# A change to a kernel

A Trainium2 kernel in Tile. Each change is traced through the code before it is run; then its result is given, and at the end why.

## The reference

~~~python
import jax, jax.numpy as jnp
from jax import lax
import numpy as np
D_MODEL = 2048
BATCH = 1
SEQ = 1024
DEPTH = 1
MIX_W = D_MODEL
ATT_W = MIX_W // 2
HEAD_DIM = 128
N_ATT_HEADS = ATT_W // HEAD_DIM
CONV_W = MIX_W // 4
CONV_TAPS = 3
POOL_W = MIX_W - ATT_W - CONV_W
POOL_WINDOWS = (2, 4, 8, 16)
POOL_GROUP = POOL_W // len(POOL_WINDOWS)
Q_BLOCK = 128
LN_EPS = 1e-5
DEEPNORM_ALPHA = (2 * DEPTH) ** 0.25
DEEPNORM_BETA = (8 * DEPTH) ** -0.25
IN_WIDTHS = (ATT_W, ATT_W, ATT_W, ATT_W, N_ATT_HEADS,
             CONV_W, CONV_W, CONV_W, CONV_W, POOL_W, POOL_W)
IN_W = sum(IN_WIDTHS)
IN_SPLITS = tuple(sum(IN_WIDTHS[:i + 1]) for i in range(len(IN_WIDTHS) - 1))
kernel_name = "hybrid_fox_shortconv_pool_deepnorm"
def layer_norm(x, g, b):
    x32 = x.astype(jnp.float32)
    mu = jnp.mean(x32, axis=-1, keepdims=True)
    var = jnp.mean(jnp.square(x32 - mu), axis=-1, keepdims=True)
    return ((x32 - mu) * lax.rsqrt(var + LN_EPS) * g + b).astype(x.dtype)
def forgetting_attention(q, k, v, fg_logit, b_f):
    b, s, h, dh = q.shape
    nb = s // Q_BLOCK
    log_f = jax.nn.log_sigmoid(fg_logit.astype(jnp.float32) + b_f.astype(jnp.float32))
    cum = jnp.cumsum(log_f, axis=1)
    cum_k = jnp.transpose(cum, (0, 2, 1))
    q_blocks = q.reshape(b, nb, Q_BLOCK, h, dh).transpose(1, 0, 2, 3, 4)
    c_blocks = cum.reshape(b, nb, Q_BLOCK, h).transpose(1, 0, 3, 2)
    k_pos = jnp.arange(s)
    scale = HEAD_DIM ** -0.5
    def block(args):
        qb, cb, i = args
        logits = jnp.einsum('bqhd,bkhd->bhqk', qb, k).astype(jnp.float32) * scale
        logits = logits + cb[..., None] - cum_k[:, :, None, :]
        q_pos = i * Q_BLOCK + jnp.arange(Q_BLOCK)
        causal = k_pos[None, :] <= q_pos[:, None]
        logits = jnp.where(causal, logits, -jnp.inf)
        p = jax.nn.softmax(logits, axis=-1).astype(v.dtype)
        return jnp.einsum('bhqk,bkhd->bqhd', p, v)
    out = lax.map(block, (q_blocks, c_blocks, jnp.arange(nb)))
    return out.transpose(1, 0, 2, 3, 4).reshape(b, s, h * dh)
def short_conv_mixer(gate_b, gate_c, h, conv_w):
    s = h.shape[1]
    u = gate_c * h
    up = jnp.pad(u, ((0, 0), (CONV_TAPS - 1, 0), (0, 0)))
    y = conv_w[0] * up[:, 0:s]
    for j in range(1, CONV_TAPS):
        y = y + conv_w[j] * up[:, j:j + s]
    return gate_b * y
def multiscale_pool_mixer(u, pool_w, pool_scale):
    s = u.shape[1]
    u32 = u.astype(jnp.float32)
    cs = jnp.pad(jnp.cumsum(u32, axis=1), ((0, 0), (1, 0), (0, 0)))
    t1 = jnp.arange(1, s + 1, dtype=jnp.float32)
    outs = []
    for g, w in enumerate(POOL_WINDOWS):
        sl = slice(g * POOL_GROUP, (g + 1) * POOL_GROUP)
        csg = cs[:, :, sl]
        lagged = jnp.pad(csg[:, :s - w + 1], ((0, 0), (w - 1, 0), (0, 0)))
        count = jnp.minimum(t1, float(w))
        mean = (csg[:, 1:] - lagged) / count[None, :, None]
        z = (mean - u32[:, :, sl]).astype(u.dtype)
        outs.append(jnp.einsum('bsc,cd->bsd', z, pool_w[g]))
    return jnp.concatenate(outs, axis=-1) * pool_scale
def setup_inputs(seed: int = 0) -> dict:
    key = jax.random.key(seed)
    ks = jax.random.split(key, 10)
    x = jax.random.normal(ks[0], (BATCH, SEQ, D_MODEL), jnp.float32)
    w_in = jax.random.normal(ks[1], (DEPTH, D_MODEL, IN_W), jnp.float32) * D_MODEL ** -0.5
    b_f = jax.random.uniform(ks[2], (DEPTH, N_ATT_HEADS), jnp.float32, 1.0, 4.0)
    conv_w = jax.random.normal(ks[3], (DEPTH, CONV_TAPS, CONV_W), jnp.float32) * CONV_TAPS ** -0.5
    pool_w = jax.random.normal(ks[4], (DEPTH, len(POOL_WINDOWS), POOL_GROUP, POOL_GROUP),
                               jnp.float32) * POOL_GROUP ** -0.5
    pool_scale = 1.0 + 0.1 * jax.random.normal(ks[5], (DEPTH, POOL_W), jnp.float32)
    w_out = jax.random.normal(ks[6], (DEPTH, MIX_W, D_MODEL), jnp.float32) * (
        MIX_W ** -0.5 * DEEPNORM_BETA)
    ln_g = 1.0 + 0.1 * jax.random.normal(ks[7], (DEPTH, D_MODEL), jnp.float32)
    ln_b = 0.02 * jax.random.normal(ks[8], (DEPTH, D_MODEL), jnp.float32)
    return {"x": x, "w_in": w_in, "b_f": b_f, "conv_w": conv_w, "pool_w": pool_w,
            "pool_scale": pool_scale, "w_out": w_out, "ln_g": ln_g, "ln_b": ln_b}
def reference(x, w_in, b_f, conv_w, pool_w, pool_scale, w_out, ln_g, ln_b):
    b, s, _ = x.shape
    for l in range(DEPTH):
        proj = jnp.einsum('bsd,de->bse', x, w_in[l])
        (q, k, v, g_att, fg, c_b, c_c, c_h, g_conv, p_u, g_pool) = jnp.split(
            proj, IN_SPLITS, axis=-1)
        heads = (b, s, N_ATT_HEADS, HEAD_DIM)
        y_att = forgetting_attention(q.reshape(heads), k.reshape(heads), v.reshape(heads),
                                     fg, b_f[l]) * jax.nn.silu(g_att)
        y_conv = short_conv_mixer(c_b, c_c, c_h, conv_w[l]) * jax.nn.silu(g_conv)
        y_pool = multiscale_pool_mixer(p_u, pool_w[l], pool_scale[l]) * jax.nn.silu(g_pool)
        y = jnp.concatenate([y_att, y_conv, y_pool], axis=-1)
        y = jnp.einsum('bse,ed->bsd', y, w_out[l])
        x = layer_norm(DEEPNORM_ALPHA * x + y, ln_g[l], ln_b[l])
    return x
_drawn_inputs = setup_inputs
def setup_inputs(seed=0):
    import zlib
    import numpy as np
    out = dict(_drawn_inputs(seed))
    spreads = {}
    factors = {'pool_scale': 4.361, 'ln_b': 2.873}
    for name, (base, spread) in spreads.items():
        noise = np.random.default_rng([zlib.crc32(name.encode()), seed]).standard_normal(out[name].shape)
        drawn = base * np.exp(spread * noise) if base else spread * noise
        out[name] = __import__('jax').numpy.asarray(drawn.astype(out[name].dtype))
    for name, factor in factors.items():
        out[name] = (out[name] * factor).astype(out[name].dtype)
    return out
~~~

## The kernel

This version passes the check below. Parts that the changes do not touch are left out, as marked.

~~~python
from collections import deque
from contextlib import ExitStack
import concourse.bass as bass
import concourse.tile as tile
from concourse import mybir
from concourse._compat import with_exitstack
from concourse.masks import make_identity
F32 = mybir.dt.float32
F32R = mybir.dt.float32r
AF = mybir.ActivationFunctionType
ALU = mybir.AluOpType
AX = mybir.AxisListType
P = 128
D = 2048
S = 1024
KT = D // P
NH = 8
NST = S // P
H = S // 2
WINDOWS = (2, 4, 8, 16)
LN_EPS = 1e-5
ALPHA = 2.0 ** 0.25
SCALE = 128.0 ** -0.5
MASKED = -3.0e38
KH = KT // 2
N_PAIRS = 28
WARM_UP = 8
EARLY = 8
AHEAD = 12
ALWAYS = {"xa": (4, 8), "xb": (4, 8), "xc": (4, 8), "wr": (2, 4), "wh": (4, 3)}
FIRST = {"w1": (4, 9), "c": (4, 4), "h1": (4, 4), "xd": (4, 8)}
ROWS = {"pc": (4, 7), "qk": (4, 4)}
SECOND = {"v": (4, 3), "t": (2, 11), "m": (2, 5), "pt": (4, 3)}
THIRD = {"ys": (4, 5), "gb": (4, 4), "st": (2, 6), "wx": (4, 2)}
def pair_roles():
    conv = [[("conv", g), ("gate", g)] for g in range(4)]
    pool = [("pool", g) for g in range(4)]
    between = conv + [pool[:2], pool[2:3], pool[3:], []]
    return [role for h in range(NH) for role in [("vg", h), ("qk", h)] + between[h]]
@with_exitstack
def layer(ctx: ExitStack, tc: tile.TileContext, xt, x, wp, wf, b_f, conv_w, pool_w, pool_scale,
          w_out, ln_g, ln_b, out):
    nc = tc.nc
    const = ctx.enter_context(tc.tile_pool(name="const", bufs=1))
    ps = ctx.enter_context(tc.tile_pool(name="ps", bufs=1, space=bass.MemoryType.PSUM))
    dr = ctx.enter_context(tc.tile_pool(name="dr", bufs=1, space=bass.MemoryType.DRAM))
    n_names = [0]
    def nm(s):
        n_names[0] += 1
        return f"{s}_{n_names[0]}"
    pools, bufs, open_pools = {}, {}, []
    def enter(name, tags):
        pool = tc.tile_pool(name=name, bufs=1, reuse_waits="tile")
        open_pools.append(pool)
        entered = pool.__enter__()
        for tag, (_, n) in tags.items():
            pools[tag], bufs[tag] = entered, n
        return entered
    def leave():
        open_pools.pop().__exit__(None, None, None)
    def tile_of(shape, dtype, name, tag):
        return pools[tag].tile(shape, dtype, tag=tag, bufs=bufs[tag], name=nm(name))
    def f4(name, tag):
        return tile_of([P, S], F32, name, tag)
    def hl(name, tag):
        return tile_of([P, 2, H], F32R, name, tag)
    def half(name, tag):
        return tile_of([P, H], F32, name, tag)
    enter("always", ALWAYS)
    enter("first", FIRST)
    def bank(tag):
        return ps.tile([P, 512], F32, tag=tag, bufs=4, name=nm(tag))
    def split(hi, lo, src):
        nc.scalar.copy(hi, src)
        nc.vector.tensor_tensor(lo, src, hi.bitcast(F32), ALU.subtract)
    def split_tile(t, src):
        split(t[:, 0], t[:, 1], src)
    def mm3(acc, wh, wl, xh, xl, start, stop, **more):
        nc.tensor.matmul(acc, wh, xh, start=start, stop=False, **more)
        nc.tensor.matmul(acc, wh, xl, start=False, stop=False, **more)
        nc.tensor.matmul(acc, wl, xh, start=False, stop=stop, **more)
    ident = const.tile([P, P], F32, tag="ident", name="ident")
    make_identity(nc, ident)
    mask = const.tile([P, P], F32, tag="mask", name="mask")
    nc.gpsimd.memset(mask, 0.0)
    nc.gpsimd.affine_select(out=mask, in_=mask, compare_op=ALU.is_ge, fill=MASKED, base=0,
                            pattern=[[1, P]], channel_multiplier=-1)
    inv_count = const.tile([P, 16], F32, tag="invc", name="inv_count")
    for i in range(16):
        nc.gpsimd.memset(inv_count[:, i : i + 1], 1.0 / (i + 1))
    warm = bank("aux")
    zeros = half("zeros", "wr")[:, :P]
# ... lines 93 to 96 left out
    bf_sb = const.tile([P, NH], F32, tag="bf", name="bf_sb")
    cw_sb = const.tile([P, 4, 3], F32, tag="cw", name="cw_sb")
    psc_sb = const.tile([P, 4], F32, tag="psc", name="psc_sb")
    y_dram = dr.tile([KT, 2, P, H], F32, tag="yd", name="y_dram")
    a_dram = dr.tile([N_PAIRS, P, S], F32, tag="ad", name="a_dram")
    b_dram = dr.tile([N_PAIRS, P, S], F32, tag="bd", name="b_dram")
    t_dram = dr.tile([N_PAIRS, P, S], F32, tag="td", name="t_dram")
    s4_dram = dr.tile([KH, P, H], F32, tag="s4d", name="s4_dram")
    sy_dram = dr.tile([4, KH, P, H], F32, tag="syd", name="sy_dram")
    o_dram = dr.tile([2, 4, KH, P, H], F32, tag="od", name="o_dram")
    m_dram = dr.tile([NH * 4, H], F32, tag="md", name="m_dram")
    side = deque()
    ticks = [0]
    def at(slot, step):
        while len(side) <= slot:
            side.append([])
        side[slot].append(step)
    def tick():
        ticks[0] += 1
        if ticks[0] % 3 == 0 and side:
            for step in side.popleft():
                step()
    stream = deque()
    ready = deque()
    plan = deque()
    ahead, n_split = [2], [0]
    def fill():
        while plan and len(stream) < 2:
            raw = half("wr", "wr")
            nc.sync.dma_start(raw, plan.popleft())
            stream.append(raw)
    def next_w():
        fill()
        while stream and len(ready) < ahead[0]:
            n_split[0] += 1
            t = hl("wh", "wx" if n_split[0] % 5 < ahead[0] - 2 else "wh")
            split_tile(t, stream.popleft())
            ready.append((t[:, 0], t[:, 1]))
            fill()
        return ready.popleft()
    xs = {}
    def take(name, k, tag):
        xs[name, k] = hl("x" + name, tag)
        return xs[name, k]
    early_x = {}
    def load_early(k):
        w, wh = f4("we", "w1"), tile_of([P, S], F32R, "weh", "h1")
        r01 = early_x[k] = f4("xrow", "c")
        raw = r01[:, :H]
        wl = tile_of([P, S], F32R, "wel", "h1")
        cuts = [0, 128, 512] if k == 0 else [0, 512]
        for c0, c1 in zip(cuts, cuts[1:]):
            nc.sync.dma_start(raw[:, c0:c1], xt[k, :, c0:c1])
        per = 2 if k == 0 else EARLY
        w3, wp3 = w.rearrange("p (a c) -> p a c", a=EARLY), wp[:EARLY, 0, :, k * P : k * P + P]
        for a in range(0, EARLY, per):
            nc.sync.dma_start(w3[:, a : a + per], wp3[a : a + per].rearrange("a p c -> p a c"))
        split_tile(take("11", k, "xa"), raw)
        for a in range(0, EARLY, per):
            cs = slice(a * P, (a + per) * P)
            split(wh[:, cs], wl[:, cs], w[:, cs])
        return wh, wl
    def load_sums(k):
        r01, r23 = early_x.pop(k), f4("xrow", "w1")
        raw, r3, r1, r2 = r01[:, :H], r01[:, H:], r23[:, :H], r23[:, H:]
        nc.sync.dma_start(r1, xt[k, :, H:])
        nc.sync.dma_start(r2, xt[KH + k, :, H:])
        nc.vector.tensor_tensor(r3, raw, r1, ALU.subtract)
        nc.vector.tensor_tensor(r1, r1, r2, ALU.add)
        nc.vector.tensor_tensor(r2, r1, raw, ALU.subtract)
        for name, tag, r in (("s2", "xb", r2), ("s1", "xc", r1), ("s3", "xd", r3)):
            split_tile(take(name, k, tag), r)
    class Pair:
        def __init__(self, p):
            self.p = p
            self.raw = {}
            self.ca = None
        def load(self, *blocks):
            for i in blocks:
                t = f4("wb", "w1")
                nc.sync.dma_start(t, wp[self.p, i])
                self.raw[i] = t
        def mix(self):
            r = self.raw
            self.t3 = f4("t3", "w1")
            nc.gpsimd.tensor_tensor(self.t3, r[3], r[1], ALU.subtract)
            nc.vector.tensor_tensor(r[1], r[1], r[0], ALU.subtract)
            nc.vector.tensor_tensor(r[3], r[3], r[1], ALU.subtract)
        def mix_last(self):
            r = self.raw
            nc.gpsimd.tensor_tensor(r[2], r[2], r[3], ALU.subtract)
        def store_mixed(self):
            nc.sync.dma_start(t_dram[self.p], self.raw[2])
        def early(self, acc):
            t = half("early", "wh")
            nc.scalar.copy(t, acc)
            nc.sync.dma_start(a_dram[self.p, :, :H], t)
        def products(self):
            def start():
                self.ca = f4("ca", "c")
                if self.p < AHEAD:
                    nc.sync.dma_start(self.ca[:, :H], a_dram[self.p, :, :H])
            def p6():
                if self.ca is None:
                    start()
                self.b = bank("aux")
                return self.b
            def after_p6():
                self.u2 = half("u2", "wh")
                nc.vector.tensor_tensor(self.u2, self.b, self.ca[:, :H], ALU.add)
            def p5():
                self.c = bank("acc")
                return self.c
            def after_p5():
                self.cb = f4("cb", "c")
                nc.vector.tensor_tensor(self.cb[:, :H], self.c, self.u2, ALU.add)
            def after_p7():
                nc.vector.tensor_tensor(self.ca[:, H:], self.b, self.ca[:, :H], ALU.add)
                nc.vector.tensor_tensor(self.cb[:, H:], self.c, self.ca[:, H:], ALU.add)
                nc.sync.dma_start(a_dram[self.p], self.ca)
                nc.sync.dma_start(b_dram[self.p], self.cb)
            yield self, lambda: self.raw[3], "s2", p6, after_p6
            yield self, lambda: self.raw[1], "s1", p5, after_p5
            yield self, lambda: self.t3, "s3", lambda: self.b, after_p7
        def first_product(self):
            def p1():
                self.a = bank("acc")
                return self.a
            def after_p1():
                if self.p < AHEAD:
                    return self.early(self.a)
                self.ca = f4("ca", "c")
                nc.scalar.copy(self.ca[:, :H], self.a)
            return self, lambda: self.raw[0], "11", p1, after_p1
    def operand(src):
        t = [tile_of([P, S], F32R, "wop", "h1") for _ in range(2)]
        split(t[0], t[1], src)
        return t
    def multiply(parts, name, acc):
        wh, wl = parts
        more = name == "s3"
        for k in range(KH):
            ws, xk = slice(k * P, k * P + P), xs[name, k]
            mm3(acc, wh[:, ws], wl[:, ws], xk[:, 0], xk[:, 1], not more and k == 0, k == KH - 1,
                skip_group_check=more)
    fw = const.tile([P, KT, 2, NH], F32R, tag="fw", name="fw")
    fgt = const.tile([P, NST, 2 * NH], F32, tag="fgt", name="fgt")
    def gate_sums(name, k0):
        acc = bank("aux")[: 2 * NH]
        for k in range(KH):
            w = fw[:, k0 + k].rearrange("p a b -> p (a b)")
            x = xs[name, k]
            nc.tensor.matmul(acc, w, x[:, 0], start=k == 0, stop=False)
            nc.tensor.matmul(acc, w, x[:, 1], start=False, stop=k == KH - 1)
        flat = half("gs", "wh")[: 2 * NH]
        nc.scalar.copy(flat, acc)
        return flat
    def turned_sums(flat):
        turned = bank("aux")[:, : 8 * NH].rearrange("p (a b) -> p a b", a=4)
        for st in range(4):
            nc.tensor.transpose(turned[:, st], flat[:, st * P : st * P + P], ident[: 2 * NH, : 2 * NH])
        return turned
    def make_s4(k):
        r21, r22, r11, r12 = (half("xr", "wr") for _ in range(4))
        for r, e, h in ((r21, k, 1), (r22, KH + k, 1), (r11, k, 0), (r12, KH + k, 0)):
            nc.sync.dma_start(r, xt[e, :, h * H : h * H + H])
        nc.vector.tensor_tensor(r21, r21, r22, ALU.add)
        nc.vector.tensor_tensor(r21, r21, r11, ALU.subtract)
        nc.vector.tensor_tensor(r12, r12, r21, ALU.subtract)
        nc.sync.dma_start(s4_dram[k], r12)
    class OutBlocks:
        def __init__(self, i, k):
            self.i, self.k = i, k
        def load(self):
            i, k = self.i, self.k
            self.t = [half("wo", tag) for tag in ("wr", "wr", "wr", "wh")]
            for t, e, c in zip(self.t, (KH + k, KH + k, k, k), (0, 1, 0, 1)):
                nc.sync.dma_start(t, w_out[e, :, i * S + c * H : i * S + c * H + H])
        def mix(self):
            b11, b12, b21, b22 = self.t
            t3 = half("wo", "wh")
            nc.gpsimd.tensor_tensor(t3, b22, b12, ALU.subtract)
            nc.gpsimd.tensor_tensor(b12, b12, b11, ALU.subtract)
            nc.gpsimd.tensor_tensor(b22, b22, b12, ALU.subtract)
            nc.gpsimd.tensor_tensor(b21, b21, b22, ALU.subtract)
            self.t = b12, b22, t3, b21
        def store(self):
            for j, t in enumerate(self.t):
                nc.sync.dma_start(o_dram[self.i, j, self.k], t)
    pairs = [Pair(p) for p in range(N_PAIRS)]
    banks = [bank("acc") for _ in range(4)] + [bank("aux") for _ in range(4)]
    for k in range(KH):
        wh, wl = load_early(k)
        for a in range(EARLY):
            ws, x11 = slice(a * P, a * P + P), xs["11", k]
            mm3(banks[a], wh[:, ws], wl[:, ws], x11[:, 0], x11[:, 1], k == 0, k == KH - 1)
        if k:
            load_sums(k - 1)
    for p in pairs[EARLY:AHEAD]:
        p.load(0)
    load_sums(KH - 1)
    for a in range(EARLY):
        pairs[a].early(banks[a])
    fraw = half("fraw", "wr")[:, : KT * NH].rearrange("p (a b) -> p a b", b=NH)
    nc.sync.dma_start(fraw, wf)
    split(fw[:, :, 0], fw[:, :, 1], fraw)
    nc.sync.dma_start(bf_sb, b_f.partition_broadcast(P))
    nc.sync.dma_start(cw_sb, conv_w)
    nc.sync.dma_start(psc_sb, pool_scale)
    def replace(name, tag, src):
        for k in range(KH):
            t = take(name, k, tag)
            r = half("xr", "wr")
            nc.sync.dma_start(r, src[k])
            split_tile(t, r)
    LATER = (("12", 2), ("22", None), ("s4", 3))
    def plan_product(p, j):
        i = LATER[j][1]
        src = t_dram[p] if i is None else wp[p, i]
        for c in range(2):
            plan.append(src[:, c * H : c * H + H])
    groups = [(0, 1)] + [(p,) for p in range(2, N_PAIRS - 2)] + [(N_PAIRS - 2, N_PAIRS - 1)]
    for group in groups:
        for j in range(3):
            for p in group:
                plan_product(p, j)
    order = [p for both in zip(pairs[:AHEAD], pairs[AHEAD:]) for p in both] + pairs[2 * AHEAD :]
    place = {p.p: n for n, p in enumerate(order)}
    def in_order():
        for p in pairs[EARLY:AHEAD]:
            yield p.first_product()
        for p in order[:-2]:
            if p.p >= AHEAD:
                yield p.first_product()
            yield from p.products()
        for p in order[-2:]:
            yield p.first_product()
        yield from (step for both in zip(*(p.products() for p in order[-2:])) for step in both)
    def load_place(n):
        order[n].load(0, 1, 3, 2)
    def beside(p, name):
        if name == "11" and p < AHEAD:
            if p == EARLY:
                load_place(0)
            if p == AHEAD - 2:
                load_place(1)
            if p == AHEAD - 1:
                order[0].mix()
                order[0].mix_last()
            return
        n = place[p]
        if name == ("s2" if p < AHEAD else "11") and n + 1 < N_PAIRS:
            order[n + 1].mix()
            order[n + 1].mix_last()
        if name == "s2" and n < N_PAIRS - 2:
            pairs[p].store_mixed()
            if n - 1 in outs:
                outs[n - 1].store()
            if n in outs:
                outs[n].load()
        if name == "s1":
            if n in outs:
                outs[n].mix()
            if n in gate_sums_at:
                env["sums"] = gate_sums(gate_sums_at[n], 0)
        if name == "s3":
            if n + 2 < N_PAIRS:
                load_place(n + 2)
            if 3 <= n < 7:
                make_s4(2 * n - 6)
                make_s4(2 * n - 5)
            if n == 2:
                nc.vector.tensor_copy(fgt[:, :4], turned_sums(env["sums"]))
            if n == 3:
                nc.vector.tensor_tensor(fgt[:, 4:], fgt[:, :4], turned_sums(env["sums"]), ALU.subtract)
        if (n, name) == (N_PAIRS - 1, "11"):
            replace("12", "xa", xt[KH:, :, :H])
        if (n, name) == (N_PAIRS - 1, "s2"):
            for q in order[-2:]:
                q.store_mixed()
            replace("22", "xb", xt[KH:, :, H:])
        if (n, name) == (N_PAIRS - 1, "s1"):
            replace("s4", "xc", s4_dram)
            for q in (0, 1):
                t = half("c11", "wr")
                nc.sync.dma_start(t, a_dram[q, :, :H])
                banks_set.append(preset(t))
    def preset(block):
        acc = bank("acc")
        nc.scalar.copy(acc, block)
        return acc
    banks_set = deque()
    env, gate_sums_at = {}, {2: "11", 3: "s3"}
    outs = {7 + n: OutBlocks(n % 2, n // 2) for n in range(2 * KH)}
    def first_pass():
        ahead_of = in_order()
        step = next(ahead_of)
        parts = operand(step[1]())
        while step:
            after_it = next(ahead_of, None)
            parts_after = None
            p, _, name, bank_of, follow = step
            if after_it and (p.p, name) != (AHEAD - 1, "11"):
                parts_after = operand(after_it[1]())
            multiply(parts, name, bank_of())
            follow()
            beside(p.p, name)
            if after_it and parts_after is None:
                parts_after = operand(after_it[1]())
            step, parts = after_it, parts_after
    first_pass()
    leave()
    enter("rows", ROWS)
    small = enter("second", SECOND)
    def gate_logits(n):
        env = {}
        def sums():
            env["flat"] = gate_sums(("12", "22")[n], KH)
        def turn():
            ns = slice(n * 4, n * 4 + 4)
            nc.vector.tensor_tensor(fgt[:, ns], turned_sums(env["flat"]), fgt[:, ns], ALU.add)
        return sums, turn
    gate_tmp = half("gatetmp", "t")
    fgz, az, lf, before, t2, poly = (
        gate_tmp[:, i * NST * NH : (i + 1) * NST * NH].rearrange("p (a b) -> p a b", b=NH) for i in range(6))
    sums_of = half("sumsof", "t")
    tri, ones = sums_of[:, :P], sums_of[:, P : 2 * P]
    nc.vector.memset(ones, 1.0)
    nc.gpsimd.memset(tri, 1.0)
    nc.gpsimd.affine_select(out=tri, in_=tri, compare_op=ALU.is_ge, fill=0.0, base=0,
                            pattern=[[1, P]], channel_multiplier=-1)
    def gate_bias():
        nc.vector.tensor_tensor(fgz, fgt[:, :, :NH], fgt[:, :, NH:], ALU.add)
        for st in range(NST):
            nc.gpsimd.tensor_tensor(fgz[:, st], fgz[:, st], bf_sb, ALU.add)
    def log_gates():
        nc.scalar.activation(az, fgz, AF.Abs)
        nc.scalar.activation(az, az, AF.Exp, scale=-1.0)
        nc.vector.tensor_scalar(t2, az, 2.0, None, ALU.add)
        nc.vector.reciprocal(t2, t2)
        nc.vector.tensor_tensor(az, az, t2, ALU.mult)
        nc.vector.tensor_tensor(t2, az, az, ALU.mult)
        nc.vector.tensor_scalar(poly, t2, 1.0 / 17, None, ALU.mult)
        for k in (15, 13, 11, 9, 7, 5, 3):
            nc.vector.scalar_tensor_tensor(poly, poly, 1.0 / k, t2, ALU.add, ALU.mult)
        nc.vector.scalar_tensor_tensor(poly, poly, 1.0, az, ALU.add, ALU.mult)
        nc.vector.tensor_scalar(lf, fgz, 0.0, None, ALU.min)
        nc.vector.scalar_tensor_tensor(lf, poly, -2.0, lf, ALU.mult, ALU.add)
        nc.vector.memset(before[:, 0], 0.0)
        for st in range(1, NST):
            nc.vector.tensor_tensor(before[:, st], before[:, st - 1], lf[:, st - 1], ALU.add)
    ncum = const.tile([P, NH, NST], F32, tag="ncum", name="ncum")
    def sum_gates():
        acc = bank("aux")[:, : NST * NH]
        nc.tensor.matmul(acc, tri, lf.rearrange("p a b -> p (a b)"), start=True, stop=False)
        nc.tensor.matmul(acc, ones, before.rearrange("p a b -> p (a b)"), start=False, stop=True)
        nc.vector.tensor_scalar(ncum, acc.rearrange("p (a b) -> p b a", b=NH), -1.0, None, ALU.mult)
    for n, slot in ((0, 3), (1, 7)):
        sums, turn = gate_logits(n)
# ... lines 456 to 460 left out
    def load_pair(p):
        ca, cb = f4("pa", "pc"), f4("pb", "pc")
        nc.sync.dma_start(ca, a_dram[p])
        nc.sync.dma_start(cb, b_dram[p])
        arrived[p] = ca, cb
    def block_of(p, j):
        ca, cb = arrived[p]
        return (ca[:, :H], ca[:, H:], cb[:, :H])[j]
    def second(p, j, acc, then):
        name = LATER[j][0]
        for c in range(2):
# ... lines 472 to 478 left out
            if c == 0:
                then()
        at(0, lambda: take_block(p, j, acc))
    def silu(g):
        nc.scalar.activation(g, g, AF.Silu)
        return g
    def store_y(e, y, n):
        nc.sync.dma_start(y_dram[e, n], y[:, n * H : n * H + H])
    def split_qk(part, scale=None):
        th = hl("qk", "qk")
        if scale is None:
            split(th[:, 0], th[:, 1], part)
        else:
            nc.scalar.activation(th[:, 0], part, AF.Copy, scale=scale)
            nc.vector.scalar_tensor_tensor(th[:, 1], part, scale, th[:, 0].bitcast(F32), ALU.mult, ALU.subtract)
        return th
    def attention(h, qs, ks, vt, gate):
        t, pt, v, o, top, down, total = {}, {}, {}, {}, {}, {}, {}
        def turn_v(n):
            def go():
                acc, th = bank("aux"), hl("v", "v")
                for a in range(4):
                    c = (n * 4 + a) * P
                    nc.tensor.transpose(acc[:, a * P : a * P + P], vt[:, c : c + P], ident)
                split(th[:, 0], th[:, 1], acc)
                v[n] = th
            return go
        def first(n, j):
            return max(0, j - 4 * n) * P
        def scores(n, j):
            def go():
# ... lines 510 to 512 left out
                if cw < c0:
                    nc.gpsimd.memset(tj[:, cw:c0], 0.0)
                acc = bank("aux")
                js = slice(j % 4 * P, j % 4 * P + P)
                kj = ks[j // 4]
                mm3(acc[:, cw:], kj[:, 0, js], kj[:, 1, js], qs[n][:, 0, cw:], qs[n][:, 1, cw:], True, True)
                ck = ncum[:, h, j : j + 1]
                plain = c0
# ... lines 521 to 528 left out
        def fold(kept, n, j, op, eng):
            c0 = first(n, j)
            if j == 1:
                kept[n] = half("m", "m")
                if c0:
                    eng.tensor_copy(kept[n][:, :c0], t[n, 0][:, :c0])
            prev = t[n, 0] if j == 1 else kept[n]
            eng.tensor_tensor(kept[n][:, c0:], prev[:, c0:], t[n, j][:, c0:], op)
        def fold_max(n, j, acc, ck, plain):
            c0 = first(n, j)
            if j == 1:
                top[n] = half("m", "m")
                if c0:
                    nc.vector.tensor_copy(top[n][:, :c0], t[n, 0][:, :c0])
            prev, m = t[n, 0] if j == 1 else top[n], top[n]
            if c0 < plain:
                nc.vector.tensor_tensor(m[:, c0:plain], prev[:, c0:plain], t[n, j][:, c0:plain], ALU.max)
            if plain < H:
                nc.vector.scalar_tensor_tensor(m[:, plain:], acc[:, plain:], ck, prev[:, plain:], ALU.add, ALU.max)
        def across(m, op):
            turned = half("mt", "m")
            part = small.tile([P, 16], F32, tag="part", bufs=2, name=nm("part"))
            quads = small.tile([32, 4, 16], F32, tag="quads", bufs=2, name=nm("quads"))
            w = small.tile([32, 32], F32, tag="w32", bufs=2, name=nm("w32"))
            nc.gpsimd.memset(w, 0.0)
            nc.vector.transpose(turned, m)
            nc.vector.tensor_reduce(part, turned.rearrange("p (b k) -> p b k", k=32), AX.X, op)
            for a in range(4):
                nc.scalar.copy(quads[:, a], part[a * 32 : a * 32 + 32])
            nc.vector.tensor_reduce(w[:, :16], quads.rearrange("p a b -> p b a"), AX.X, op, negate=op == ALU.max)
            return w
        def to_all(w, r):
            turned = small.tile([32, 32], F32, tag="w32t", bufs=2, name=nm("w32t"))
            nc.vector.transpose(turned, w)
            nc.sync.dma_start(m_dram[r].rearrange("(b p) -> b p", p=32), turned[:16])
            spread = half("mb", "m")
            nc.sync.dma_start(spread, m_dram[r].partition_broadcast(P))
            return spread
        def find_top(n):
            def go():
                down[n] = to_all(across(top[n], ALU.max), h * 4 + n)
            return go
        def shift(n, j):
            def go():
                tj, c0 = t[n, j], first(n, j)
                tc.keep_in_program_order(nc.vector.tensor_tensor(tj[:, c0:], tj[:, c0:], down[n][:, c0:], ALU.add))
            return go
        def probs(n, j):
            def go():
                tj, c0 = t[n, j], first(n, j)
                nc.scalar.activation(tj[:, c0:], tj[:, c0:], AF.Exp)
                if j:
                    fold(total, n, j, ALU.add, nc.gpsimd)
            return go
        def parts(n, j):
            def go():
                cw, th = min(first(n, j), 256), hl("pt", "pt")
                split(th[:, 0, cw:], th[:, 1, cw:], t[n, j][:, cw:])
                pt[n, j] = th
            return go
        def values(n, j):
            def go():
                if j == 0:
                    o[n] = bank("aux")
                cw = min(first(n, j), 256)
                js = slice(j % 4 * P, j % 4 * P + P)
                vj, th = v[j // 4], pt.pop((n, j))
                mm3(o[n][:, cw:], vj[:, 0, js], vj[:, 1, js], th[:, 0, cw:], th[:, 1, cw:], j == 0, j == 4 * n + 3)
            return go
        def invert(n):
            def go():
                w = across(total[n], ALU.add)
                nc.vector.reciprocal(w[:, :16], w[:, :16])
                total[n] = to_all(w, h * 4 + 2 + n)
            return go
        def finish(n):
            def go():
                y = gate[:, n * H : n * H + H]
                nc.vector.tensor_tensor(y, o[n], y, ALU.mult)
                nc.vector.tensor_tensor(y, y, total[n], ALU.mult)
                store_y(h, gate, n)
                if n:
                    at(1, sums_of_y(h, gate))
            return go
        for n, s0, e0 in ((0, 3, 12), (1, 7, 20)):
            js = 4 * n + 4
            for j in range(js):
                at(s0 + j, scores(n, j))
                at(e0 + j, shift(n, j))
                at(e0 + j + 1, probs(n, j))
            for j in range(js):
                at(e0 + j + 2, parts(n, j))
                at(e0 + j + 3, values(n, j))
            at(s0 + js, find_top(n))
            at((4, 9)[n], turn_v(n))
            at(e0 + js + 2, invert(n))
            at(e0 + js + 7, finish(n))
    def pool_steps(g, u, gate):
        w = WINDOWS[g]
        env = {}
        def means():
            src, d, i = u, 1, 0
            sums = [f4("sum", "qk"), f4("sum", "qk")]
            while d < w:
                dst = sums[i % 2]
                nc.gpsimd.tensor_copy(dst[:, :d], src[:, :d])
                nc.gpsimd.tensor_tensor(dst[:, d:], src[:, d:], src[:, : S - d], ALU.add)
                src, d, i = dst, 2 * d, i + 1
            env["z"] = sums[i % 2]
            nc.gpsimd.tensor_tensor(src[:, : w - 1], src[:, : w - 1], inv_count[:, : w - 1], ALU.mult)
            nc.gpsimd.tensor_scalar(src[:, w - 1 :], src[:, w - 1 :], 1.0 / w, None, ALU.mult)
            nc.gpsimd.tensor_tensor(env["z"], src, u, ALU.subtract)
            pw = small.tile([P, P], F32, tag="pw", bufs=1, name=nm("pw"))
            nc.sync.dma_start(pw, pool_w[g])
            env["pw"] = pw
        def split_pw():
            pwh = small.tile([P, 2, P], F32R, tag="pwh", bufs=1, name=nm("pwh"))
            split(pwh[:, 0], pwh[:, 1], env["pw"])
            env["pw"] = pwh
        def split_z(n):
            def go():
                z = hl("z", "pt")
                split(z[:, 0], z[:, 1], env["z"][:, n * H : n * H + H])
                env["z", n] = z
            return go
        def mix(n):
            def go():
                ns = slice(n * H, n * H + H)
                acc, pwh, z = bank("aux"), env["pw"], env["z", n]
                mm3(acc, pwh[:, 0], pwh[:, 1], z[:, 0], z[:, 1], True, True)
                nc.vector.scalar_tensor_tensor(gate[:, ns], acc, psc_sb[:, g : g + 1], gate[:, ns],
                                               ALU.mult, ALU.mult)
                store_y(12 + g, gate, n)
                if n:
                    at(1, difference(4 + g, gate))
            return go
        for slot, step in ((7, means), (9, split_pw), (13, split_z(0)), (14, split_z(1)), (16, mix(0)), (17, mix(1))):
            at(slot, step)
    def difference(k, y):
        def go():
            s3 = half("s3y", "m")
            nc.gpsimd.tensor_tensor(s3, y[:, :H], y[:, H:], ALU.subtract)
            nc.sync.dma_start(sy_dram[2, k], s3)
        return go
    def sums_of_y(k, y):
        def go():
            a21, s3 = half("a21", "m"), half("s3y", "m")
            nc.sync.dma_start(a21, y_dram[KH + k, 1])
            nc.sync.dma_start(s3, sy_dram[2, k])
            nc.gpsimd.tensor_tensor(s3, y[:, H:], s3, ALU.subtract)
            nc.sync.dma_start(sy_dram[1, k], s3)
            nc.gpsimd.tensor_tensor(a21, y[:, H:], a21, ALU.add)
            nc.sync.dma_start(sy_dram[0, k], a21)
            nc.gpsimd.tensor_tensor(y[:, :H], y[:, :H], s3, ALU.subtract)
            nc.sync.dma_start(sy_dram[3, k], y[:, :H])
        return go
    def conv_steps(g, cc, cb):
        u, y = cb, cc
        def taps():
            nc.vector.tensor_scalar(y, u, cw_sb[:, g, 2:3], None, ALU.mult)
            nc.vector.scalar_tensor_tensor(y[:, 1:], u[:, : S - 1], cw_sb[:, g, 1:2], y[:, 1:], ALU.mult, ALU.add)
        def last_tap():
            nc.vector.scalar_tensor_tensor(y[:, 2:], u[:, : S - 2], cw_sb[:, g, 0:1], y[:, 2:], ALU.mult, ALU.add)
        at(2, taps)
        at(3, last_tap)
        return y
    def conv_gate(g, y, gate, b):
        nc.gpsimd.tensor_tensor(y, y, silu(gate), ALU.mult)
        def last():
            nc.vector.tensor_tensor(y, y, b, ALU.mult)
            for n in range(2):
                store_y(8 + g, y, n)
            at(1, difference(g, y))
        at(3, last)
    held = {}
    def take_block(p, j, acc):
# ... lines 705 to 713 left out
        elif (role, j) == ("conv", 2):
            nc.vector.tensor_tensor(dst, acc, ca[:, :H], ALU.mult)
            nc.gpsimd.tensor_tensor(cb[:, H:], cb[:, H:], ca[:, H:], ALU.mult)
        else:
            nc.scalar.copy(dst, acc)
    def use(role, g, a, b):
        if role == "vg":
            held[g] = a, b
        elif role == "qk":
            attention(g, *held.pop(("qk", g)), *held.pop(g))
        elif role == "pool":
            pool_steps(g, b, silu(a))
        elif role == "conv":
            held["conv"] = conv_steps(g, a, b)
        else:
            conv_gate(g, held.pop("conv"), a, b)
    BLOCKS = {
        "y11": ("xa", lambda k: y_dram[KH + k, 0]),
        "ys3": ("xb", lambda k: sy_dram[2, k]),
        "ys2": (lambda k: "pc" if k < 4 else "qk", lambda k: sy_dram[1, k]),
        "ys1": (lambda k: "pc" if k < 3 else "ys", lambda k: sy_dram[0, k]),
        "y22": ("xb", lambda k: y_dram[k, 1]),
        "y12": (lambda k: "pc" if k < 4 else "qk", lambda k: y_dram[k, 0]),
        "ys4": (lambda k: "pc" if k < 3 else "ys", lambda k: sy_dram[3, k]),
    }
    def fetch(name, k, slot):
        tag, src = BLOCKS[name]
        raw = []
        def load():
            raw.append(half("yr", "wr"))
            nc.sync.dma_start(raw[0], src(k))
        at(slot, load)
        at(slot + 2, lambda: split_tile(take(name, k, tag if isinstance(tag, str) else tag(k)), raw[0]))
    def b_block(i, j, h, k):
        return w_out[k + KH * (1 - h), :, i * S + j * H : i * S + j * H + H]
    WEIGHTS = {
        "y11": lambda i, k: b_block(i, 0, 0, k), "ys3": lambda i, k: o_dram[i, 2, k],
        "ys2": lambda i, k: o_dram[i, 1, k], "ys1": lambda i, k: o_dram[i, 0, k],
        "y22": lambda i, k: o_dram[i, 3, k], "y12": lambda i, k: b_block(i, 0, 1, k),
        "ys4": lambda i, k: b_block(i, 1, 1, k),
    }
    for name in WEIGHTS:
# ... lines 756 to 762 left out
    def preset_next():
        if in_turn and len(banks_set) < 1:
            banks_set.append(preset(block_of(*in_turn.popleft())))
    for group in groups:
        for j in range(3):
            for p in group:
                second(p, j, banks_set.popleft(), preset_next)
            if j == 0:
                for p in range(group[-1] + 1, min(group[-1] + 2 + (group[-1] == N_PAIRS - 3), N_PAIRS)):
                    load_pair(p)
                if group == groups[-1]:
# ... lines 774 to 778 left out
        for p in group:
            at(1, lambda p=p: use(*roles[p], *arrived.pop(p)))
    part = {}
    def view(name, i, st, tag=None):
        if (name, i, st // 2) not in part:
            part[name, i, st // 2] = f4(name, tag)
        return part[name, i, st // 2][:, st % 2 * H : st % 2 * H + H]
    bst = {}
    def stats_of(s, r):
        if s not in bst:
            bst[s] = (small.tile([P, 5, 6], F32, tag="bst", bufs=8, name=nm("bst")), [])
        n = len(bst[s][1])
        bst[s][1].append(n)
        nc.vector.bn_stats(bst[s][0][:, n], r)
    PLACE = {"c11": (0, 0), "c12": (0, 1), "c21": (4, 0), "c22": (4, 1)}
    def load_x(name, i, st):
        s, c = PLACE[name][0] + st, 2 * i + PLACE[name][1]
        xr = half("xr", "st")
        nc.sync.dma_start(xr, x[s * P : s * P + P, c * H : c * H + H])
        return xr
    def residual_at(slot, i, st):
        env = {}
        def load():
            env["x"] = load_x("c22", i, st)
        def work():
            r = view("c22", i, st)
            nc.vector.scalar_tensor_tensor(r, env["x"], ALPHA, r, ALU.mult, ALU.add)
            stats_of(4 + st, r)
        at(slot, load)
        at(slot + 3, work)
    GOES_TO = {"y22": "c21", "y12": "c11", "ys4": "c12"}
# ... lines 810 to 812 left out
        def load():
            env["x"] = load_x(GOES_TO[name], i, st)
        def work():
            acc = out_banks[name, i, st] = bank(tag)
            if name == "ys2":
                nc.scalar.copy(acc, view("c11", i, st))
            else:
                nc.scalar.activation(acc, env["x"], AF.Copy, scale=ALPHA)
                last_x[0] = env["x"]
# ... lines 822 to 824 left out
    def evac(name, i, st, acc, preset):
# ... lines 826 to 829 left out
        elif name == "ys2":
# ... lines 831 to 834 left out
            else:
                nc.vector.tensor_tensor(u2, acc, view("c11", i, st), ALU.add)
                nc.gpsimd.tensor_tensor(u3, u3, u2, ALU.add)
        elif name == "ys1":
            c12 = view("c12", i, st)
# ... lines 840 to 859 left out
    eps = const.tile([P, 1], F32, tag="eps", name="eps")
    nc.gpsimd.memset(eps, LN_EPS)
    gb = []
    def load_gb():
        for src in (ln_g, ln_b):
            for hh in range(2):
                t = f4("gb", "gb")
                nc.sync.dma_start(t, src[hh * S : hh * S + S].partition_broadcast(P))
                gb.append(t)
    def norm_steps(s, tail=False):
        env = {}
        def stats():
            n = len(bst[s][1])
            mv = small.tile([P, 4], F32, tag="stat", bufs=6, name=nm("mv"))
# ... lines 874 to 876 left out
            nt = small.tile([P, 4], F32, tag="stat", bufs=6, name=nm("nt"))
# ... lines 878 to 883 left out
        def piece(c):
            def go():
# ... lines 886 to 889 left out
                if tail and c in ((1, 2) if s < 3 else (2,)):
                    nc.scalar.activation(r, r, AF.Identity, bias=nt[:, 3:4], scale=nt[:, 2:3])
                    nc.gpsimd.tensor_tensor(r, r, g, ALU.mult)
                    nc.gpsimd.tensor_tensor(r, r, b, ALU.add)
                else:
                    nc.vector.scalar_tensor_tensor(r, r, mv[:, 0:1], g, ALU.subtract, ALU.mult)
                    nc.vector.scalar_tensor_tensor(r, r, nt[:, 2:3], b, ALU.mult, ALU.add)
                nc.sync.dma_start(out[s * P : s * P + P, c * H : c * H + H], r)
# ... lines 898 to 900 left out
    def keep_w(k, slot):
        def load():
            last[k] = half("wl", "wr")
            nc.sync.dma_start(last[k], WEIGHTS["ys4"](1, k))
        def parts():
            t = hl("wlast", "xb")
            split_tile(t, last[k])
            last[k] = t
        at(slot, load)
        at(slot + 2, parts)
    def after(name, i):
# ... lines 912 to 930 left out
        if name == "y22":
# ... lines 932 to 935 left out
            else:
                for st in range(4):
                    for n, step in enumerate(norm_steps(4 + st)):
                        at(1 + 5 * st + n, step)
                for k in range(KH):
                    keep_w(k, 2 + 5 * k // 2)
    sequence = [(name, i) for name in WEIGHTS for i in range(2)]
    tag_of = lambda n: "acc" if n < 4 or n % 2 else "aux"
    for n, (name, i) in enumerate(sequence[:-1]):
        out_product(name, i, tag_of(n))
        after(name, i)
# ... lines 947 to 949 left out
    for st in range(4):
        cuts = [0, H] if st < 3 else [0, H // 2, H]
        sl = slice(st * P, st * P + P)
        for n, (c0, c1) in enumerate(zip(cuts, cuts[1:])):
            acc = out_banks["ys4", 1, st]
            if n:
# ... lines 956 to 972 left out
def kernel(**inputs):
# ... lines 974 to 984 left out
    wp = np.stack([[wb[i, :, :, s : s + P] for i in range(2) for s in pair] for pair in starts])
    wp = wp.transpose(0, 1, 3, 2, 4).reshape(N_PAIRS, 4, P, S)
    wf = w_in[:, f0 : f0 + NH].reshape(KT, P, NH).transpose(1, 0, 2)
    ins = {
# ... lines 989 to 995 left out
        "pool_scale": a["pool_scale"].reshape(4, P).T,
        "w_out": a["w_out"].reshape(KT, P, D),
        "ln_g": a["ln_g"].reshape(D),
        "ln_b": a["ln_b"].reshape(D),
# ... lines 1000 to 1002 left out
    for name, v in ins.items():
        arrays[name] = np.ascontiguousarray(v)
        args.append(nc.dram_tensor(name, arrays[name].shape, F32, kind="ExternalInput").ap())
    args.append(nc.dram_tensor("out", (S, D), F32, kind="ExternalOutput").ap())
# ... lines 1007 to 1011 left out
~~~

## The check

Each version is built for the chip and then run in the instruction-level simulator with its race detector on. The run must end, and the outputs must be finite and agree with the reference within bounds. A version can fail by a data race, a semaphore race, a deadlock, NaN or inf, wrong values, a read of memory that it has not written, or a refusal by the build. The simulator fills memory that was never written with NaN and refuses most reads of bytes that still belong to an earlier tile. Tile gives a tile its slot at its first write; tiles of one tag take their slots in the order in which the code first writes them, while other ready work may be reordered; a deadlock over slots is found when the kernel is built. The race detector takes semaphore waits and drains, with what follows from them, as order. Queue order serves between TensorE's matmuls and transposes, except in the row-tile case below; on another engine it does not order a compute instruction's write after an earlier compute instruction's read, whatever the distance. It also counts as data races, when nothing orders them, two engines on one PSUM bank and 32-partition quadrant, reads included; two matmuls from different row tiles of one tiling mode into one bank and quadrant; and two Pool instructions in which different Q7 cores both read or both write the same 16 partitions, the cores being counted from each operand's start partition. A wait on an engine's compute instruction covers its earlier compute instructions. Most reads of SBUF or PSUM bytes last written under another tensor's name are refused, padding included.

## Change 1, to the kernel above

~~~diff
--- before.py
+++ after.py
@@ -178,15 +178,15 @@
                 self.raw[i] = t
         def mix(self):
             r = self.raw
-            self.t3 = f4("t3", "w1")
+            self.t1, self.t2, self.t3 = r[0], f4("t2", "w1"), r[1]
+            nc.vector.tensor_tensor(self.t1, r[1], r[0], ALU.subtract)
+            nc.vector.tensor_tensor(self.t2, r[3], self.t1, ALU.subtract)
             nc.gpsimd.tensor_tensor(self.t3, r[3], r[1], ALU.subtract)
-            nc.vector.tensor_tensor(r[1], r[1], r[0], ALU.subtract)
-            nc.vector.tensor_tensor(r[3], r[3], r[1], ALU.subtract)
         def mix_last(self):
             r = self.raw
-            nc.gpsimd.tensor_tensor(r[2], r[2], r[3], ALU.subtract)
+            nc.gpsimd.tensor_tensor(r[2], r[2], self.t2, ALU.subtract)
         def store_mixed(self):
-            nc.sync.dma_start(t_dram[self.p], self.raw[2])
+            tc.keep_in_program_order(nc.sync.dma_start(t_dram[self.p], self.raw[2]))
         def early(self, acc):
             t = half("early", "wh")
             nc.scalar.copy(t, acc)
@@ -215,8 +215,8 @@
                 nc.vector.tensor_tensor(self.cb[:, H:], self.c, self.ca[:, H:], ALU.add)
                 nc.sync.dma_start(a_dram[self.p], self.ca)
                 nc.sync.dma_start(b_dram[self.p], self.cb)
-            yield self, lambda: self.raw[3], "s2", p6, after_p6
-            yield self, lambda: self.raw[1], "s1", p5, after_p5
+            yield self, lambda: self.t2, "s2", p6, after_p6
+            yield self, lambda: self.t1, "s1", p5, after_p5
             yield self, lambda: self.t3, "s3", lambda: self.b, after_p7
         def first_product(self):
             def p1():
@@ -271,7 +271,8 @@
             i, k = self.i, self.k
             self.t = [half("wo", tag) for tag in ("wr", "wr", "wr", "wh")]
             for t, e, c in zip(self.t, (KH + k, KH + k, k, k), (0, 1, 0, 1)):
-                nc.sync.dma_start(t, w_out[e, :, i * S + c * H : i * S + c * H + H])
+                src = w_out[e, :, i * S + c * H : i * S + c * H + H]
+                tc.keep_in_program_order(nc.sync.dma_start(t, src))
         def mix(self):
             b11, b12, b21, b22 = self.t
             t3 = half("wo", "wh")
@@ -282,7 +283,7 @@
             self.t = b12, b22, t3, b21
         def store(self):
             for j, t in enumerate(self.t):
-                nc.sync.dma_start(o_dram[self.i, j, self.k], t)
+                tc.keep_in_program_order(nc.sync.dma_start(o_dram[self.i, j, self.k], t))
     pairs = [Pair(p) for p in range(N_PAIRS)]
     banks = [bank("acc") for _ in range(4)] + [bank("aux") for _ in range(4)]
     for k in range(KH):
@@ -357,11 +358,11 @@
         if name == "s1":
             if n in outs:
                 outs[n].mix()
+            if n + 2 < N_PAIRS:
+                load_place(n + 2)
             if n in gate_sums_at:
                 env["sums"] = gate_sums(gate_sums_at[n], 0)
         if name == "s3":
-            if n + 2 < N_PAIRS:
-                load_place(n + 2)
             if 3 <= n < 7:
                 make_s4(2 * n - 6)
                 make_s4(2 * n - 5)
@@ -387,7 +388,8 @@
         return acc
     banks_set = deque()
     env, gate_sums_at = {}, {2: "11", 3: "s3"}
-    outs = {7 + n: OutBlocks(n % 2, n // 2) for n in range(2 * KH)}
+    out_places = sorted([*range(5, 2 * AHEAD, 2), 8, 12, 16, 20, 24, 25])
+    outs = {n: OutBlocks(m % 2, m // 2) for m, n in enumerate(out_places)}
     def first_pass():
         ahead_of = in_order()
         step = next(ahead_of)
~~~

### Trace

1. The hunks, in order.
 - `mix`: `t1` is now `r[0]` overwritten in place, `t2` is a new `w1` tile, and `t3` is `r[1]` overwritten in place. `mix_last` reads `t2`.
 - `store_mixed`: the DMA is wrapped in `tc.keep_in_program_order`.
 - `products`: the s2 operand is `t2` and the s1 operand is `t1`. `first_product` is untouched and still reads `self.raw[0]`.
 - `OutBlocks.load` and `store`: their DMAs are wrapped in the same way (tags `wr` and `wh`, DRAM `o_dram`).
 - `beside`: `load_place(n + 2)` moves from "s3" to "s1" (tag `w1`).
 - `outs`: the places change from 7..22 to `sorted([*range(5, 24, 2), 8, 12, 16, 20, 24, 25])`.

2. Algebra of `mix`. Old: t3 = r3 - r1, r1' = r1 - r0, r3' = r3 - r1'. New: t1 = r1 - r0, t2 = r3 - t1, t3 = r3 - r1. The raw r1 and r3 are both intact when t3 is formed, because t1 goes into r[0] and t2 into fresh bytes. `mix_last` gives r2 - t2, as before. The in-place outputs have the same access pattern as one input, and all operands are SBUF fp32 on Vector or Pool. The three values agree with the old ones.

3. Does anything still need the raw r[0] after `mix`? `first_product` yields `lambda: self.raw[0]` for "11". Pairs 8 to 11 load block 0 alone with `p.load(0)` and use it before their `load_place`, so they are safe.
 Pair 12 is `order[1]`. At n = 0 (pair 0), `beside(0, "s2")` meets `name == ("s2" if p < AHEAD else "11")` and runs `order[1].mix()`, which writes pair 12's r[0] with r1 - r0. In `in_order`, pair 12's `first_product` comes after pair 0's s3, so `operand(after_it[1]())` for it is called in the s3 iteration, two iterations later.
 It therefore splits r1 - r0 in place of block 0. Tile orders that read after the Vector write, so there is no race, only a wrong operand.

4. Middle and last trips of the same question. Place 2 is pair 1, which has no later "11". Place 3 is pair 13, mixed at pair 1's s2, with its "11" operand taken at pair 1's s3: wrong again. Pair 24 at n = 24 is mixed at (pair 23, "11"), before its own "11": wrong.
 Pair 27 is mixed beside (26, "11"), but in that iteration its operand is taken before `multiply` and `beside`, so pair 27 alone is right. Pairs 12 to 26 put a wrong first product into `ca[:, :H]`, and from there into `cb` and `a_dram`. These values are finite but wrong, and only the final comparison would see them.

5. Slots of `w1` (9 tiles of 4 KiB per partition). Does the earlier `load_place` overrun them? Before n = 0 the tiles are pair 0's four, pair 12's four and pair 0's t2: nine, after the "we", "xrow" and block-0 tiles have been read.
 At (0, "s2"), t2 has had its operand read and r[0] (now t1) has been read for s1, since operands are taken before `beside`. Pair 0's r3 was last read in `mix`. Three can be freed and pair 12's t2 takes one. `store_mixed` then frees r2.
 At (0, "s1"), t3 has already been split for s3, so pair 0 holds nothing. Pair 12 holds r0, r1, r2 and t2, and four loads make eight. No tile waits on a later one. This closes.

6. The new `outs` places: 5, 7, 8, 9, 11, 12, 13, 15, 16, 17, 19, 20, 21, 23, 24, 25, which is sixteen, matching 2 * KH. With m as index, place 5 is (0, 0), place 7 is (1, 0), place 24 is (0, 7) and place 25 is (1, 7).

7. `wr` at place 5 against `make_s4`, which runs for 3 <= n < 7. At (5, "s3") the block still holds b12 and b21 in `wr`, since its `store` comes at (6, "s2"). b11 was freed by `mix` at (5, "s1"), so two of the four slots are free for r21, r22, r11 and r12.
 The add of r21 and r22 needs only those two and frees r22; r11 takes that slot and is freed by the second operation; then r12 follows. The reads waiting for slots depend on ready Vector work, not on the later store. No cycle shows, although the wrappers' exact effect in the builder is not printed.

8. Adjacent places 7 and 8. At (8, "s2"), `outs[7].store()` precedes `outs[8].load()`, so b12, b21, b22 and t3 are all read before the new tiles are needed. In `wh`, u2 takes the third slot beside b22 and t3, and those two are freed by the store. This closes.

9. Is every block stored? `store` is called from one place: under `if name == "s2" and n < N_PAIRS - 2:`, with `if n - 1 in outs`. N_PAIRS - 2 is 26.
 Place 5 is stored at n = 6, place 24 at n = 25. Place 25 needs n = 26, and 26 < 26 is false. The branch at (27, "s2") calls only `q.store_mixed()`.
 The old last place was 22, stored at 23. In the new version `outs[25]` is loaded and mixed, then never stored, so `o_dram[1, j, 7]` has no writer for j = 0..3.

10. Who reads those bytes? `WEIGHTS` gives `"ys3": lambda i, k: o_dram[i, 2, k]`, and likewise ys2, ys1 and y22. `sequence` covers every name with i in range(2), and each Strassen product sums KH = 8 blocks, as `multiply` does. The loop that fills the plan is left out, but the names say i = 1, k = 7 is needed four times. The fetch through `next_w` is a DMA from DRAM that nothing wrote, so the bytes are NaN or the access is refused.

11. The wrapped DMAs add order only. Their operands are still DRAM and SBUF on the sync queue, and the load and store tiles still carry Tile's dependencies. As the Trainium skill's DMA page says, queue order is no completion order, but Tile's completion waits on the tiles remain.

12. Weighing. Two faults are certain on every schedule. The lost r[0] yields finite wrong values, visible only in the final comparison. The missing store of place 25 makes the output projection read `o_dram[1, 0..3, 7]`, which was never written. That is met earlier, at the read itself, ahead of any comparison. The forecast is a failure by a read of unwritten memory.

Verdict before the run: it reads memory that it has not written, or goes out of bounds (chance of passing: 2 in 100).

### Result

The version produced NaN or inf.

~~~text
NonfiniteError: o_dram_116 has 65536 nan elements, 100%
~~~

## Trying a fix

Step 9 finds this: `outs[25]` is never stored. The 65536 NaN elements are 128 x 512, one block of `o_dram`. Its store must also run at n = 26. Step 3's hidden slip, `t1` overwriting `r[0]` before "11" reads it, needs a separate tile for `t1`.

~~~diff
--- before.py
+++ after.py
@@ -179,8 +179,8 @@
         def mix(self):
             r = self.raw
-            self.t1, self.t2, self.t3 = r[0], f4("t2", "w1"), r[1]
+            self.t1, self.t2, self.t3 = f4("t1", "w1"), r[3], r[1]
             nc.vector.tensor_tensor(self.t1, r[1], r[0], ALU.subtract)
+            nc.gpsimd.tensor_tensor(self.t3, r[3], r[1], ALU.subtract)
             nc.vector.tensor_tensor(self.t2, r[3], self.t1, ALU.subtract)
-            nc.gpsimd.tensor_tensor(self.t3, r[3], r[1], ALU.subtract)
         def mix_last(self):
             r = self.raw
@@ -352,4 +352,5 @@
         if name == "s2" and n < N_PAIRS - 2:
             pairs[p].store_mixed()
+        if name == "s2":
             if n - 1 in outs:
                 outs[n - 1].store()
~~~

Place 25 is now stored at (26, "s2"), before pair 27's `u2` needs a third free `wh` slot. Raw `r[0]` survives until its "11" operand is split. A mixed pair then holds five `w1` tiles, and `load_place` at "s1" adds four: exactly nine, with the current pair's tiles all read. The remaining risk is that tight count together with the program-order wrappers, whose exact effect is not printed; a pass is likely. Chance of passing: 85 in 100.

The patched version passed the check.

The run confirms that a version with both edits passes; neither edit was tested alone, and no chip ran it. The patch cures the missing store and, by the code, the lost `r[0]`, and keeps the new places and the earlier `load_place`. It gives up `t1` in `r[0]` and the fresh `t2`, which in `r[3]` now waits for Pool's `t3`. "a third free `wh` slot" is false: with `b22` and `t3` held, pair 27's `u2` would be a fourth tile for three slots. "exactly nine" holds only while the next pair's "11" is pending.

## Why change 1 failed

A guarded store must reach the last place that is scheduled. That comes from the code's own bound, `n < N_PAIRS - 2`. Before the change the places ended at 22, so the last store ran at n = 23. On a chip the weights would be whatever bytes lay there (not run).

The second fault, which no run showed, has its own rule: a tile may be overwritten in place only after the last reader of its old value in the code has been written out, since Tile keeps the order of the accesses, not the value meant. The old `mix` left `r[0]` whole.

The trace in hindsight. The forecast had the right fault, though its verdict named the kind as a read of unwritten memory and the check reported NaN, one of the two ways that step 10 allowed. Step 9 decided it. One sentence of step 9 is too strong: the branch at (27, "s2") calls `replace("22", ...)` besides `q.store_mixed()`. Neither stores an `OutBlocks`, so its conclusion stands.

Step 10 rested partly on the left-out loop after `for name in WEIGHTS:`; the message settles that a block without a writer is read. Step 7 left the wrapper's effect open; the build was not stopped by a slot deadlock, and the patched version, which keeps the wrappers, passed.

Steps 3 and 4 named a second fault, in the fifteen pairs 12 to 26. The first run stopped without showing it. The patched version removes both faults at once, so its pass does not measure the second one separately; that rests on the code.

To carry over. When a change moves deferred work to new places in a schedule, check that the last place still reaches the guarded step that stores its result, with the guard's bound worked out in numbers.
